# A change to a kernel

A Trainium2 kernel in raw Bass. Each change is traced through the code before it is run; then its result is given, and at the end why.

## The inputs

From the reference program:

~~~python
D_MODEL = 1024
BATCH = 1
SEQ = 512
DEPTH = 2
N_EVEN = (DEPTH + 1) // 2
N_ODD = DEPTH // 2
D_FF = 256 * ((8 * D_MODEL // 3 + 255) // 256)
NORM_EPS = 1e-6
SC_WIDTH = D_MODEL // 2
SC_KERNEL = 3
ATT_HEAD_DIM = 64
ATT_HEADS = D_MODEL // 128
ATT_WIDTH = ATT_HEADS * ATT_HEAD_DIM
IDX_HEADS = D_MODEL // 128
IDX_DIM = ATT_HEAD_DIM
TOPK_MAX = 256
Q_BLOCK = 128
EV_MIX_WIDTH = SC_WIDTH + ATT_WIDTH
EV_PROJ = 3 * SC_WIDTH + 3 * ATT_WIDTH + IDX_HEADS * IDX_DIM + IDX_DIM + IDX_HEADS
DN_HEAD_DIM = 128
DN_HEADS = D_MODEL // 128
DN_WIDTH = DN_HEADS * DN_HEAD_DIM
DN_KERNEL = 4
CHUNK = 64
OD_PROJ = 4 * DN_WIDTH + 2 * DN_HEADS
ROPE_THETA = 500000.0
ROPE_DIM = ATT_HEAD_DIM // 4
kernel_name = "hybrid_conv_dsa_gdn_macaron"
_drawn_inputs = setup_inputs
def setup_inputs(seed: int = 0) -> dict:
    key = jax.random.key(seed)
    ks = jax.random.split(key, 16)
    f32 = jnp.float32
    def nrm(k, shape, fan_in):
        return jax.random.normal(k, shape, f32) * fan_in ** -0.5
    x = jax.random.normal(ks[0], (BATCH, SEQ, D_MODEL), f32)
    positions = jnp.broadcast_to(jnp.arange(SEQ, dtype=jnp.int32), (BATCH, SEQ))
    norm_gain = 1.0 + 0.02 * jax.random.normal(ks[1], (DEPTH, 3, D_MODEL), f32)
    ffn_w_gate = nrm(ks[2], (DEPTH, 2, D_MODEL, D_FF), D_MODEL)
    ffn_w_up = nrm(ks[3], (DEPTH, 2, D_MODEL, D_FF), D_MODEL)
    ffn_w_down = nrm(ks[4], (DEPTH, 2, D_FF, D_MODEL), D_FF)
    ev_w_in = nrm(ks[5], (N_EVEN, D_MODEL, EV_PROJ), D_MODEL)
    ev_conv_w = nrm(ks[6], (N_EVEN, SC_KERNEL, SC_WIDTH), SC_KERNEL)
    ev_w_out = nrm(ks[7], (N_EVEN, EV_MIX_WIDTH, D_MODEL), EV_MIX_WIDTH)
    od_w_in = nrm(ks[8], (N_ODD, D_MODEL, OD_PROJ), D_MODEL)
    od_conv_w = nrm(ks[9], (N_ODD, DN_KERNEL, 3 * DN_WIDTH), DN_KERNEL)
    od_a_log = jnp.log(jax.random.uniform(ks[10], (N_ODD, DN_HEADS), f32, 1.0, 16.0))
    dt = jnp.exp(jax.random.uniform(ks[11], (N_ODD, DN_HEADS), f32, math.log(1e-3), math.log(1e-1)))
    od_dt_bias = dt + jnp.log(-jnp.expm1(-dt))
    od_o_gain = 1.0 + 0.02 * jax.random.normal(ks[12], (N_ODD, DN_HEAD_DIM), f32)
    od_w_out = nrm(ks[13], (N_ODD, DN_WIDTH, D_MODEL), DN_WIDTH)
    final_gain = 1.0 + 0.02 * jax.random.normal(ks[14], (D_MODEL,), f32)
    return {"x": x, "positions": positions, "norm_gain": norm_gain,
            "ffn_w_gate": ffn_w_gate, "ffn_w_up": ffn_w_up, "ffn_w_down": ffn_w_down,
            "ev_w_in": ev_w_in, "ev_conv_w": ev_conv_w, "ev_w_out": ev_w_out,
            "od_w_in": od_w_in, "od_conv_w": od_conv_w, "od_a_log": od_a_log,
            "od_dt_bias": od_dt_bias, "od_o_gain": od_o_gain, "od_w_out": od_w_out,
            "final_gain": final_gain}
def setup_inputs(seed=0):
    import zlib
    import numpy as np
    out = dict(_drawn_inputs(seed))
    spreads = {}
    factors = {}
    for name, (base, spread) in spreads.items():
        noise = np.random.default_rng([zlib.crc32(name.encode()), seed]).standard_normal(out[name].shape)
        drawn = base * np.exp(spread * noise) if base else spread * noise
        out[name] = __import__('jax').numpy.asarray(drawn.astype(out[name].dtype))
    for name, factor in factors.items():
        out[name] = (out[name] * factor).astype(out[name].dtype)
    return out
~~~

## The kernel

This version passes the check below. Parts that the changes do not touch are left out, as marked.

~~~python
from contextlib import ExitStack
import numpy as np
import concourse.bass as bass
from concourse import mybir
F32 = mybir.dt.float32
F32R = mybir.dt.float32r
I32 = mybir.dt.int32
ALU = mybir.AluOpType
ACT = mybir.ActivationFunctionType
P = 128
D = 1024
T = 512
# ... lines 13 to 19 left out
HEADS = 8
HD = 64
# ... lines 22 to 27 left out
EV_UNITS = [("ik", 0)] + [("iq", m) for m in range(4)] + [("q", m) for m in range(4)] \
    + [(w, m) for m in range(4) for w in "kv"] + [(w, m) for m in range(4) for w in "cxb"]
OD_UNITS = [("ba", 0)] + [(w, h) for h in range(HEADS) for w in "kqv"] + [("z", h) for h in range(HEADS)]
ROPED = ("iq", "k", "q")
TURNED = [u for u, (kind, _) in enumerate(EV_UNITS) if kind == "ik" or kind in ROPED]
FFN_UNITS, FFN_STEPS = 2 * FT + 2 * KT, FT + KT
EV_N, EV_S = FFN_UNITS, FFN_STEPS
# ... lines 35 to 43 left out
EVO0 = EV0 + len(EV_UNITS)
# ... lines 45 to 52 left out
BLK = 16
# ... lines 54 to 56 left out
CONSTS = ["ident", "ones", "tri", "neg_future", "dup", "dup_rot", "block", "block_eye"] + [f"level{l}" for l in UPPER]
# ... lines 58 to 62 left out
PAIRS = HEADS // 2
# ... lines 64 to 68 left out
def ev_extras():
    index, add, top = {}, {}, {}
    for i, pair in enumerate(IDX_ORDER):
        u = IDX_FROM + i // 2
        index[u * KT + IDX_PLACES[i % 2]] = pair
        add[u * KT + ADD_PLACES[i % 2]] = pair
# ... lines 75 to 79 left out
    return index, add, top
POOL_UNIT = 4
ATT_SLOT = 17 * KT + 7
ATT_STEPS = {"logits": 0, "scale": 3, "turn": 7, "values": 11, "mix": 13}
def attention_slots():
    slots = len(EV_UNITS) * KT - ATT_SLOT - max(ATT_STEPS.values())
    out = {}
    for p in range(ATT_PAIRS):
        for step, at in ATT_STEPS.items():
            out.setdefault(ATT_SLOT + p * slots // ATT_PAIRS + at, []).append((step, p))
    for steps in out.values():
        steps.sort(key=lambda e: e[1])
# ... lines 92 to 102 stand in the diff
FIRST = 12
BLK_TILE = 3
SP_BLOCKS, ACT_BLOCKS = range(5), range(5, BLOCKS)
def delta_slots():
    per = 3 * KT
    out = {}
    for g in range(HEADS):
        for behind, chain in ((2, CHAIN2), (1, CHAIN1)):
            for name, at in chain.items():
                slot = SLOT_0[name] if g == 0 and name in SLOT_0 else per * (g + behind) + FIRST + at
# ... lines 113 to 125 left out
IDX_PAIRS, ATT_PAIRS = (TT - 1) * PAIRS, TT * PAIRS
STACKED = 16 * 4
# ... lines 128 to 141 left out
def program(nc, A, out):
    with ExitStack() as ctx:
        def sem(name):
            return ctx.enter_context(nc.semaphore(name))
# ... lines 146 to 156 left out
        silu_g = sb("silu_g", [2, T])
        act_f = sb("act_f", [2, T])
# ... lines 159 to 161 left out
        hf = sb("hf", [2, T])
        const = {name: consts[:, i, :] for i, name in enumerate(CONSTS)}
# ... lines 164 to 182 left out
        part = act_f[:, 1, :]
        ev = Plan()
        emix_hi, emix_lo = ev("emix_hi", [KT, T], F32R), ev("emix_lo", [KT, T], F32R)
        k_dup = ev("k_dup", [HEADS, 2, T], F32R)
        y_f = nc.alloc_sbuf_tensor_at("y_f", [P, 4, T], F32, offset=ev.at)
        cosT, sinT = ev("cosT", [T]), ev("sinT", [T])
        ik_dup = ev("ik_dup", [2, T], F32R)
        vtok = ev("vtok", [TT, 4, P])
        turned_in, swapped = hf[:, 0, :], hf[:, 1, :]
        cbuf, ubuf = ev("cbuf", [T]), sq_acc
# ... lines 193 to 199 stand in the diff
        w_idx = spare[:, 0:TT * HEADS].rearrange("p (t h) -> p t h", t=TT)
        ev_conv = spare[:, TT * HEADS:].rearrange("p (m j) -> p m j", m=4)
        rstd_tok = ev("rstd_tok", [TT])
        rstd_2 = ev("rstd_2", [T])
        top8 = ev("top8", [8])
        soft = ev("soft", [4, 2])
        amax, asum, amax_n, arcp = (soft[:, i, :] for i in range(4))
        def stack(kind, h):
            return (emix_hi, emix_lo)[h % 2][:, (0 if kind == "iq" else 4) + h // 2, :]
# ... lines 209 to 212 left out
        g_b = silu_g[:, 0, :].rearrange("p (t c) -> p t c", t=TT)
# ... lines 214 to 217 left out
        b_low, b_top = od("b_lvl", [2, TT, P]), silu_g[:, 1, :].rearrange("p (t c) -> p t c", t=TT)
        b_lvl = {5: b_low[:, 0], 6: b_low[:, 1], 7: b_top}
        diag = act_f[:, 0, :].rearrange("p (t c) -> p t c", t=TT)
        t_inv = od("t_inv", [TT, P])
        rows, rows_tmp = od("rows", [TT, BLK]), od("rows_tmp", [TT, BLK])
# ... lines 223 to 228 left out
        pre = hf[:, 1, :]
        state, v_new = od("state", [2, P]), od("v_new", [2, P])
        e_last = od("e_last", [3, TT, 1])
        rk2, rk = od("rk2", [TT]), od("rk", [TT])
# ... lines 233 to 237 left out
        alog, dtb = od("alog", [HEADS]), od("dtb", [HEADS])
        od_conv = od("od_conv", [3 * HEADS, 4])
        o_gain = od("o_gain", [1])
        prod = nc.alloc_psum_tensor("prod", [P, 4, T], F32)
        misc = nc.alloc_psum_tensor("misc", [P, 4, T], F32)
# ... lines 243 to 248 stand in the diff
            return ap.rearrange("p (t c) -> p t c", t=TT)
        def diagonal(b):
            p = slice(b * BLK, (b + 1) * BLK)
            return a_mat[p, :, p]
# ... lines 253 to 256 left out
        hi_ready, lo_ready, unit_done, evac = sem("hi_ready"), sem("lo_ready"), sem("unit_done"), sem("evac")
        sq_ready, acc_done, sum_done, rstd_ready = sem("sq_ready"), sem("acc_done"), sem("sum_done"), sem("rstd_ready")
        hhi_ready, h_ready, y_made = sem("hhi_ready"), sem("h_ready"), sem("y_made")
        gate_scaled, silu_done, a_scaled = sem("gate_scaled"), sem("silu_done"), sem("a_scaled")
        ahi_ready, a_ready = sem("ahi_ready"), sem("a_ready")
        act_seq, dve_seq = sem("act_seq"), sem("dve_seq")
# ... lines 263 to 269 stand in the diff
        logit_mm, masked, exp_done = sem("logit_mm"), sem("masked"), sem("exp_done")
        arcp_ready, probs_ready = sem("arcp_ready"), sem("probs_ready")
        rhi_ready, rlo_ready, stacked = sem("rhi_ready"), sem("rlo_ready"), [sem(f"stacked{i}") for i in range(2)]
        att_hi, att_ready = sem("att_hi"), sem("att_ready")
        turned, probsT_ready, pv_done, y_taken = sem("turned"), sem("probsT_ready"), sem("pv_done"), sem("y_taken")
# ... lines 275 to 294 left out
        def tokens(c):
            return slice(c * TOKENS, (c + 1) * TOKENS)
# ... lines 297 to 305 left out
        def _(sp):
            def load(n, src, i=0):
                if n >= 4:
                    sp.wait_ge(lo_ready, n - 3 + 4 * i)
                sp.dma_start(raw[:, n % 4, 0:unit_width(n)], src).then_inc(raw_in[n % 4], 16)
            def ffn_loads(f, first=0):
# ... lines 312 to 314 left out
                with sp.Fori(1, 2 * FT // 4) as i:
                    for u in range(4):
                        row = i * 4 + (row0 + u)
                        sp.wait_ge(lo_ready, i * 4 + (n0 + u - 3))
                        sp.dma_start(raw[:, (n0 + u) % 4, 0:KT * P],
                                     A["w8"][bass.ds(row, 1)].rearrange("a p c -> (a p) c")).then_inc(raw_in[(n0 + u) % 4], 16)
                with sp.Fori(0, 2 * KT // 4) as i:
                    for u in range(4):
                        n = n0 + 2 * FT + u
                        row = i * 4 + (f * 2 * KT + u)
                        sp.wait_ge(lo_ready, i * 4 + (n - 3))
# ... lines 326 to 338 left out
            sp.dma_start(hf[:, 1, :].bitcast(I32), A["pos"].broadcast_to([P, T])).then_inc(ev_in, 16)
            ffn_loads(0, 4)
            for u in range(4):
                load(EV_N + u, A["w8"][EV0 + u])
            sp.wait_ge(evac, FFN_STEPS)
            sp.dma_start(ev_conv, A["ev_conv"]).then_inc(conv_in, 16)
            for u in range(4, len(EV_UNITS) + KT):
                load(EV_N + u, A["w8"][EV0 + u])
                v = u - STACK_LAG
                if 1 <= v < len(EV_UNITS) and EV_UNITS[v][0] in ROPED:
                    kind, m = EV_UNITS[v]
                    i = TURNED.index(v)
# ... lines 351 to 365 stand in the diff
                load(OD_N + u, A["w8"][OD0 + u])
            sp.wait_ge(evac, OD_S)
            sp.dma_start(alog[:], A["alog"].broadcast_to([P, HEADS])).then_inc(od_in, 16)
            sp.dma_start(dtb[:], A["dtb"].broadcast_to([P, HEADS])).then_inc(od_in, 16)
            sp.dma_start(od_conv[:], A["od_conv"]).then_inc(od_in, 16)
            sp.dma_start(o_gain[:], A["o_gain"]).then_inc(od_in, 16)
            for u in range(4, len(OD_UNITS) + KT):
# ... lines 373 to 379 left out
                if u % 3 == 1 and 0 <= g < HEADS:
                    sp.wait_ge(a_made, g + 1)
                    for b in SP_BLOCKS:
                        sp.dma_start(blocks[g, b], diagonal(b)).then_inc(blk_out, 16)
# ... lines 384 to 386 left out
                    for half, landed in ((1, blk_late), (0, blk_early)):
                        sp.dma_start(blk[:, rows_of(half)].rearrange("p k t j -> p (k t j)"),
                                     blocks[g, :, rows_of(half)].rearrange("b k t j -> b (k t j)").unsqueeze(1)
# ... lines 390 to 404 left out
        def _(pe):
            def unit(n, bank, k0, acts, first, last, i=0, between=None, wait_k=None):
                pe.wait_ge(lo_ready, n + 1 + 4 * i)
                tiles_n = unit_width(n) // P
                for k in range(tiles_n):
# ... lines 410 to 416 left out
                    ins = pe.matmul(bank, wl, hi, start=False, stop=last and k == tiles_n - 1)
# ... lines 418 to 430 left out
            def square_sum(r):
# ... lines 432 to 434 left out
                pe.matmul(misc[:, 0, :], const["ones"], sq_acc[:], start=True, stop=True).then_inc(sum_done, 1)
            def very_first_unit(bank):
                for k in range(KT + 2):
                    if k < KT:
                        if k == 0:
                            pe.wait_ge(half_lo, 1)
                        elif k == KT // 2:
                            pe.wait_ge(lo_ready, 1)
# ... lines 443 to 450 left out
            def second_unit(bank):
# ... lines 452 to 458 left out
                pe.wait_ge(lo_ready, 2)
# ... lines 460 to 462 left out
            def first_unit(r, n, bank):
                pe.wait_ge(lo_ready, n + 1)
# ... lines 465 to 474 left out
            def ffn_pe(f):
# ... lines 476 to 493 left out
                for m in range(KT - (f == NFFN - 1)):
                    s = s0 + FT + m
                    bank_free(s)
                    for half in range(2):
                        unit(n0 + 2 * FT + 2 * m + half, prod[:, 2 * (s % 2), :], half * HALF, a_act,
                             half == 0, half == 1,
                             wait_k=(lambda k, half=half: pe.wait_ge(a_ready, FT * f + half * HALF + k + 1))
                             if m == 0 else None)
            def out_pe(n0, s0, order, acts, wait_k):
# ... lines 503 to 516 left out
                pe.wait_ge(lo_ready, n0 + 1)
                part(0, order[:ACCS])
                bank_free(s0 + 1)
                pe.wait_ge(lo_ready, n0 + 2)
# ... lines 521 to 530 left out
            def idx_pe(b, j):
                p = IDX_ORDER.index((b, j))
                if p == 0:
                    pe.wait_ge(rlo_ready, 1)
                elif p >= 2:
                    pe.wait_ge(idx_added, 2 * (p - 1))
                pe.wait_ge(stacked[(j + 1) % 2], STACKED * (j // 2 + 1))
                w = (b + 1) * P
                for e in range(2):
                    for part in range(2):
                        ins = pe.matmul(misc[:, 2 * (p % 2) + e, 0:w], stack("iq", 2 * j + e)[:, b * P:(b + 1) * P],
                                        ik_dup[:, part, 0:w], start=part == 0, stop=part == 1)
                ins.then_inc(idx_mm, 1)
            def ev_side_pe(u):
                kind, m = EV_UNITS[u]
                if kind == "ik":
                    pe.wait_ge(evac, EV_S + 1)
                    pe.wait_ge(rstd_ready, 2)
                    pe.matmul(misc[:, 0, :], const["dup"], turned_in, start=True, stop=True)
                    pe.matmul(misc[:, 1, :], const["dup_rot"], turned_in, start=True, stop=True)
                    for t in range(TT):
                        pe.matmul(misc[:, 2, t * HEADS:(t + 1) * HEADS], turned_in[:, t * P:(t + 1) * P],
                                  const["ident"][:, HD:HD + HEADS], start=True, stop=True)
                    for t in range(TT):
                        at = TT * HEADS + t
                        ins = pe.matmul(misc[:, 2, at:at + 1], rstd[:, t * P:(t + 1) * P], const["ident"][:, 0:1],
                                        start=True, stop=True)
                    ins.then_inc(rot_done, 1)
                elif kind == "v":
                    pe.wait_ge(evac, EV_S + u + 1)
                    pe.wait_ge(v_taken, m)
                    for t in range(TT):
                        ins = pe.transpose(v_turned[:, t * P:(t + 1) * P], probsT[:, m % 2, t, :], const["ident"])
                    ins.then_inc(rot_done, 1)
            def att_logits(p):
                b, j = p // PAIRS, p % PAIRS
                if p == 0:
                    pe.wait_ge(roped, len(TURNED))
                    pe.wait_ge(v_taken, 4)
# ... lines 570 to 578 stand in the diff
                        ins = pe.matmul(prod[:, 1 + 2 * e, 0:w], stack("q", 2 * j + e)[:, b * P:(b + 1) * P],
                                        k_dup[:, 2 * j + e, part, 0:w], start=part == 0, stop=part == 1)
                ins.then_inc(logit_mm, 1)
            def att_turn(p):
                b = p // PAIRS
# ... lines 584 to 588 left out
                for e in range(2):
                    for c in range(b + 1):
                        ins = pe.transpose(misc[:, 1 + e, c * P:(c + 1) * P], probs[p % 2][:, e, c * P:(c + 1) * P],
                                           const["ident"])
                ins.then_inc(turned, 1)
            def att_pv(p):
                b, j = p // PAIRS, p % PAIRS
# ... lines 596 to 602 left out
            def att_pe(step, q):
                if step == "logits":
                    att_logits(q)
                elif step == "turn":
# ... lines 607 to 609 left out
            for u in range(len(EV_UNITS)):
                s = EV_S + u
                bank_free(s)
                if u == 0:
                    first_unit(1, EV_N, prod[:, 2 * (s % 2), :])
                    continue
# ... lines 616 to 624 left out
                unit(EV_N + u, prod[:, 2 * (s % 2), :], 0, h_act, True, True, between=between)
# ... lines 626 to 655 left out
            def stage_pe(g, name):
# ... lines 657 to 733 left out
                elif name == "osum":
                    pe.wait_ge(o_sq, g + 1)
                    pe.wait_ge(a_made, min(g + 3, HEADS))
                    pe.matmul(misc[:, 0, :], const["ones"], sq_acc[:], start=True, stop=True).then_inc(o_sum, 1)
# ... lines 738 to 762 left out
            for c in range(2):
                bank = prod[:, 2 * (s_last % 2) + c, 0:TOKENS]
                for half in range(2):
                    n = n_last + half
                    pe.wait_ge(lo_ready, n + 1)
# ... lines 768 to 779 left out
        def _(act):
            seq = [0]
            def link(ins):
                seq[0] += 1
                ins.then_inc(act_seq, 1)
                act.wait_ge(act_seq, seq[0])
            def split(n, i=0):
# ... lines 787 to 792 left out
                act.activation(w_hi[:, n % 2, 0:w], raw[:, n % 4, 0:w], ACT.Copy).then_inc(hi_ready, 1)
# ... lines 794 to 811 left out
            def ffn_act(f):
                n0, s0 = FFN_AT[f]
                def pair(i, tail=False, peeled=False):
                    for u in range(4):
# ... lines 816 to 823 left out
                        if u % 2 == 1:
# ... lines 825 to 827 left out
                            act.activation(dst, act_f[:, s % 2, :], ACT.Copy).then_inc(ahi_ready, 1)
                        else:
                            act.wait_ge(gate_scaled, FT * f + u // 2 + 1 + 2 * sem_i)
                            act.activation(silu_g[:, s % 2, :], silu_g[:, s % 2, :], ACT.Silu).then_inc(silu_done, 1)
# ... lines 832 to 844 left out
            def half_split(n, half):
                a = slice(half * HALF0, (half + 1) * HALF0)
                act.wait_ge((half_in[n], raw_in[n])[half], 16)
                act.activation(w_hi[:, n, a], raw[:, n, a], ACT.Copy).then_inc((half_hi, hi_ready)[half], 1)
# ... lines 849 to 868 left out
            for i in range(2):
                act.activation((sinT, cosT)[i][:], hf[:, i, :], ACT.Sin).then_inc(trig_ready, 1)
# ... lines 871 to 882 left out
            def v_act(v, k):
                m = EV_UNITS[v][1]
                if k == 0:
                    act.wait_ge(unit_done, EV_N + v + 1)
# ... lines 887 to 889 left out
                    act.activation(probsT[:, m % 2].rearrange("p t c -> p (t c)"), prod[:, 2 * ((EV_S + v) % 2), :], ACT.Copy).then_inc(evac, 1)
                elif k == 5:
                    act.wait_ge(rot_done, m + 2)
                    for t in range(TT):
                        ins = act.activation(vtok[:, t, m, :], v_turned[:, t * P:(t + 1) * P], ACT.Copy,
                                             scale=rstd_tok[:, t:t + 1])
                    ins.then_inc(v_taken, 1)
            def att_act(step, p):
                b, j = p // PAIRS, p % PAIRS
                w = (b + 1) * P
                if step == "logits":
# ... lines 901 to 903 left out
                    for e in range(2):
                        ins = act.activation(probs[p % 2][:, e, 0:w], relu_s[:, e, 0:w], ACT.Exp, bias=amax_n[:, e:e + 1],
                                             accum_out=asum[:, e:e + 1])
                    ins.then_inc(exp_done, 1)
                elif step == "scale":
                    act.wait_ge(arcp_ready, p + 1)
                    for e in range(2):
                        probs_e = probs[p % 2][:, e, 0:w]
                        ins = act.activation(probs_e, probs_e, ACT.Copy, scale=arcp[:, e:e + 1])
                    ins.then_inc(probs_ready, 1)
                elif step == "turn":
# ... lines 915 to 917 left out
                    act.activation(probsT[:].rearrange("p e t c -> p e (t c)")[:, :, 0:w], misc[:, 1:3, 0:w], ACT.Copy)\
                        .then_inc(probsT_ready, 1)
                elif step == "values":
                    act.wait_ge(pv_done, p + 1)
                    for e in range(2):
                        r = slice(HD * e, HD * e + HD)
                        ins = act.activation(y_f[r, j, b * P:(b + 1) * P], misc[r, 3, e * P:(e + 1) * P], ACT.Copy)
                    ins.then_inc(y_taken, 1)
                    if b == TT - 1:
                        act.wait_ge(y_taken, p + 1)
                        act.activation(emix_hi[:, 4 + j, :], y_f[:, j, :], ACT.Copy).then_inc(att_hi, 1)
            for u in range(1, len(EV_UNITS) + 1):
                kind, m = EV_UNITS[u - 1]
                for k in range(KT):
# ... lines 932 to 935 left out
                    if k == 0 and u > 1:
                        split(EV_N + u + 1)
                    if k == 1 and kind in ROPED:
                        swap_act(TURNED.index(u - 1))
                    if k == 3 and kind == "b":
                        act.wait_ge(y_conv, m + 1)
                        act.activation(emix_hi[:, m, :], conv_in_p, ACT.Copy).then_inc(emhi, 1)
                    if u * KT + k in index_at:
                        idx_act(*index_at[u * KT + k])
                    if k == KT - 1 and (kind == "ik" or kind in ROPED):
# ... lines 946 to 953 stand in the diff
            ffn_act(1)
            ffn_act(2)
            split(OD_N + 2)
            norm(4)
            def prep_act(j):
                if j == 4:
# ... lines 960 to 962 left out
                    link(act.activation(gt1[:], gt1[:], ACT.Exp, scale=-1.0))
                    link(act.activation(gt1[:], gt1[:], ACT.Ln, bias=1.0))
# ... lines 965 to 970 left out
            def stage_act(g, name):
                i = g % 2
                if name == "spread" and g == 0:
                    act.wait_ge(g_ready, 1)
                    act.activation(g_b[:], g_tok[:, :, 0:1].broadcast_to([P, TT, P]), ACT.Copy).then_inc(gb_ready, 1)
                    act.preload_act_table_set(SILU)
                elif name == "decay":
# ... lines 978 to 992 left out
                elif name == "mask":
# ... lines 994 to 1000 left out
                    act.activation(e_last[:, g % 3], e_row[:, :, P - 1:P], ACT.Copy)
                elif name == "blocks":
                    act.wait_ge(a_made, g + 1)
                    for b in ACT_BLOCKS:
                        act.dma_start(blocks[g, b], diagonal(b)).then_inc(blk_out, 16)
                elif name == "rk":
# ... lines 1007 to 1010 left out
                    act.activation(rk[:], rk[:], ACT.Exp, scale=0.5).then_inc(rk_ready, 1)
# ... lines 1012 to 1017 left out
                elif name == "turn":
                    act.wait_ge(t_turned, g + 1)
                    act.activation(u_inv[:, i], M[1], ACT.Copy).then_inc(tu_ready, 1)
                elif name[0] == "y":
                    l = int(name[1:])
                    act.wait_ge(y_mm, UP * g + l - LOW)
                    act.activation(half_blocks(y_lvl[:], l, 1), half_blocks(M[3], l, 1), ACT.Copy).then_inc(y_ready, 1)
                    if l > LOW + 1:
                        act.wait_ge(t_mm, TM * g + 2 * (l - LOW) - 2)
                        tm, tt = (half_blocks(m, l - 1, 0) for m in (t_inv[:], M[1]))
                        act.activation(tm, tt, ACT.Copy).then_inc(tu_ready, 1)
# ... lines 1029 to 1034 left out
                elif name == "orstd":
# ... lines 1036 to 1038 left out
                    act.activation(act_f[:, 1, :], act_f[:, 1, :], ACT.Exp, scale=-0.5).then_inc(o_rstd, 1)
            for u in range(1, len(OD_UNITS) + 1):
                kind, h = OD_UNITS[u - 1]
                dst = conv_dst(kind, h)
                for k in range(KT):
# ... lines 1044 to 1049 left out
                    if k == 2 and kind == "z":
                        act.wait_ge(evac, OD_S + u)
                        act.activation(hf[:, h % 2, :], hf[:, h % 2, :], ACT.Silu).then_inc(act_done, 1)
                    if k == 5 and kind == "z":
                        act.wait_ge(gated, h + 1)
                        act.activation(omix_hi[:, h, :], act_f[:, 0, :], ACT.Copy).then_inc(ohi, 1)
                    if k == 1 and kind in "qkv":
                        act.wait_ge(evac, OD_S + u)
                        act.activation(dst, pre, ACT.Copy, scale=od_conv[:, conv_channel(kind, h), 3:4]).then_inc(tap_done, 1)
# ... lines 1059 to 1077 left out
        def _(dve):
            seq = [0]
            def link(ins):
                seq[0] += 1
                ins.then_inc(dve_seq, 1)
                dve.wait_ge(dve_seq, seq[0])
            def split(n, i=0):
# ... lines 1085 to 1088 left out
                dve.tensor_tensor(w_lo[:, n % 2, 0:w], raw[:, n % 4, 0:w], w_hi[:, n % 2, 0:w].bitcast(F32),
                                  ALU.subtract).then_inc(lo_ready, 1)
            def lo(r, m):
                dve.wait_ge(hhi_ready, 8 * r + m + 1)
                dve.scalar_tensor_tensor(h_lo[:, m, :], x[:, m, :], gains[:, r, m:m + 1], h_hi[:, m, :].bitcast(F32),
                                         ALU.mult, ALU.subtract).then_inc(h_ready, 1)
# ... lines 1095 to 1118 left out
            def add_later_squares():
# ... lines 1120 to 1124 left out
                dve.tensor_tensor(sq_acc[:], sq_acc[:], part, ALU.add).then_inc(acc_done, KT // 2)
            def ffn_dve(f):
                n0, s0 = FFN_AT[f]
                def pair(i, tail=False, head=False):
                    for u in range(4):
# ... lines 1130 to 1140 left out
                        if u % 2 == 0:
# ... lines 1142 to 1144 left out
                            dve.tensor_tensor(silu_g[:, s % 2, :], prod[:, 2 * (s % 2), :], rstd[:], ALU.mult)\
                                .then_inc(gate_scaled, 1)
                        else:
                            dve.wait_ge(silu_done, j + 1 + 2 * sem_i)
                            dve.wait_ge(unit_done, n + 1 + 4 * sem_i)
                            dve.tensor_tensor(act_f[:, s % 2, :], silu_g[:, s % 2, :], prod[:, 2 * (s % 2) + 1, :],
                                              ALU.mult).then_inc(evac, 1)
                            dve.wait_ge(evac, s + 1 + 2 * sem_i)
                            dve.tensor_tensor(act_f[:, s % 2, :], act_f[:, s % 2, :], rstd[:], ALU.mult)\
# ... lines 1154 to 1160 left out
                            dve.tensor_tensor(dst, act_f[:, s % 2, :], hi.bitcast(F32), ALU.subtract)\
                                .then_inc(a_ready, 1)
                            dve.wait_ge(a_ready, j + 1 + 2 * sem_i)
                if f == 0:
                    pair(0, head=True)
                with dve.Fori(0 if f else 1, FT // 2 - 1) as i:
                    pair(i)
                pair(0, tail=True)
                for m in range(KT):
                    for half in range(2):
                        split(n0 + 2 * FT + 2 * m + half + 2)
# ... lines 1172 to 1183 left out
            for k in range(2):
                a = slice(k * HALF0, (k + 1) * HALF0)
                dve.wait_ge((half_hi, hi_ready)[k], 1)
                ins = dve.tensor_tensor(w_lo[:, 0, a], raw[:, 0, a], w_hi[:, 0, a].bitcast(F32), ALU.subtract)
                ins.then_inc((half_lo, lo_ready)[k], 1)
# ... lines 1189 to 1192 left out
            def idx_dve(b, j):
                p, w = IDX_ORDER.index((b, j)), (b + 1) * P
                sc = score[b][:, 0:w]
                dve.wait_ge(relu_done, p + 1)
                for e in range(2):
# ... lines 1198 to 1211 stand in the diff
                link(dve.match_replace(sc, top8[:], sc, MARK))
                if rnd == ROUNDS - 1:
                    link(dve.tensor_scalar(sc, sc, SPLIT, NEG, ALU.is_gt, ALU.mult))
            def ev_side_dve(u):
                kind, m = EV_UNITS[u]
                if kind == "ik":
                    dve.wait_ge(rot_done, 1)
                    dve.wait_ge(trig_ready, 2)
                    dve.tensor_scalar(spare[:, 0:TT * HEADS], misc[:, 2, 0:TT * HEADS],
                                      float((HEADS * HD) ** -0.5), None, ALU.mult)
                    dve.tensor_copy(rstd_tok[:], misc[:, 2, TT * HEADS:TT * HEADS + TT])
                    dve.tensor_tensor(ubuf[:], misc[:, 1, :], sinT[:], ALU.mult)
                    ik = split_hl[0][:, 1, :]
                    link(dve.tensor_tensor(ik, misc[:, 0, :], cosT[:], ALU.mult))
                    dve.tensor_tensor(ik, ik, ubuf[:], ALU.add).then_inc(roped, 1)
                    link(dve.tensor_tensor(cosT[:], cosT[:], rstd[:], ALU.mult))
# ... lines 1228 to 1235 stand in the diff
                    dve.wait_ge(evac, EV_S + u + 1)
                    dve.tensor_tensor(split_hl[i % 2][:, 1, :], with_cos, swapped, ALU.add).then_inc(roped, 1)
            def att_dve(step, p):
                b, j = p // PAIRS, p % PAIRS
                w = (b + 1) * P
                if step == "logits":
# ... lines 1242 to 1244 left out
                    mask = score[b][:, 0:w] if b else const["neg_future"]
                    for e in range(2):
                        ins = dve.tensor_tensor_reduce(relu_s[:, e, 0:w], prod[:, 1 + 2 * e, 0:w], mask, HD ** -0.5,
                                                       NEG, ALU.add, ALU.max, amax[:, e:e + 1])
                    link(ins)
# ... lines 1250 to 1253 left out
                elif step == "mix" and b == TT - 1:
                    dve.wait_ge(att_hi, j + 1)
                    dve.tensor_tensor(emix_lo[:, 4 + j, :], y_f[:, j, :], emix_hi[:, 4 + j, :].bitcast(F32), ALU.subtract)\
                        .then_inc(att_ready, 1)
            def ev_finish(u, k):
                kind, m = EV_UNITS[u]
                bank = prod[:, 2 * ((EV_S + u) % 2), :]
                if k == 0 and kind != "v":
                    dve.wait_ge(unit_done, EV_N + u + 1)
# ... lines 1263 to 1267 left out
                    elif kind in ROPED:
# ... lines 1269 to 1271 left out
                        dve.wait_ge(roped, TURNED.index(u))
# ... lines 1273 to 1281 left out
                elif k == 1:
                    if u + 2 < POOL_UNIT:
                        split(EV_N + u + 2)
                elif kind == "x" and k == 2:
# ... lines 1286 to 1288 left out
                    link(dve.tensor_scalar(cbuf[:], conv_in_p, ev_conv[:, m, 2:3], None, ALU.mult))
# ... lines 1290 to 1312 left out
            dve.wait_ge(lo_ready, EVO_N + 2)
# ... lines 1314 to 1355 left out
            def stage_dve(g, name):
# ... lines 1357 to 1378 left out
                elif name == "cv":
                    dve.wait_ge(rk_ready, g + 1)
                    dve.tensor_tensor(v_col[:, :, g], rk[:], beta[:, :, g], ALU.mult).then_inc(v_col_ready, 1)
# ... lines 1382 to 1388 left out
                elif name in ("t5", "t6", "t7"):
# ... lines 1390 to 1392 left out
                    dve.tensor_tensor(u, u, du, ALU.subtract).then_inc(tu_ready, 1)
# ... lines 1394 to 1397 left out
                elif name[:2] == "ks":
                    t = int(name[2:])
                    dve.wait_ge(ks_mm, (TT - 1) * g + t)
                    dve.scalar_tensor_tensor(resid[:, t % 2, :], X[1][:, t, :], s_col[:, t, g:g + 1], v_beta[:, i, t, :],
                                             ALU.mult, ALU.add).then_inc(resid_ready, 1)
                elif name[:2] == "st":
# ... lines 1404 to 1407 left out
                    else:
                        dve.wait_ge(state_ready, (TT - 1) * g + t)
                        dve.scalar_tensor_tensor(state[:, (t + 1) % 2, :], state[:, t % 2, :], e_last[:, g % 3, t, :],
                                                 X[1][:, t, :], ALU.mult, ALU.add).then_inc(state_ready, 1)
                elif name == "osquare":
# ... lines 1413 to 1415 left out
                    dve.tensor_tensor(sq_acc[:], sq[:, 0, :], sq[:, 1, :], ALU.add).then_inc(o_sq, 1)
# ... lines 1417 to 1420 left out
            def od_finish(u, k):
# ... lines 1422 to 1432 left out
                elif kind == "z" and k == 4:
                    dve.wait_ge(act_done, 3 * HEADS + h + 1)
                    dve.wait_ge(on_ready, h + 1)
                    dve.tensor_tensor(act_f[:, 0, :], hf[:, h % 2, :], o_n[:, h, :], ALU.mult).then_inc(gated, 1)
# ... lines 1437 to 1467 left out
            for c in range(2):
                x_c = x[:, KT - 1, tokens(c)]
                dve.wait_ge(last_unit, c + 1)
                dve.scalar_tensor_tensor(x_c, prod[:, bank + c, 0:TOKENS], 0.5, x_c, ALU.mult, ALU.add).then_inc(last_x, 1)
# ... lines 1472 to 1480 left out
        def _(pool):
            def same(m):
                return m.unsqueeze(1).broadcast_to([P, TT, P])
            def mask(l):
                pool.tensor_tensor(b_lvl[l], a_mat[:], same(const[f"level{l}"]), ALU.mult).then_inc(b_made, 1)
            def add_squares(r):
                for m in range(1, KT - (r == 6)):
# ... lines 1488 to 1491 left out
                    pool.tensor_tensor(sq_acc[:], a, sq[:, m % 2, :], ALU.add).then_inc(acc_done, 1)
                    pool.wait_ge(acc_done, ACCS * r + m)
            for m in range(1, KT // 2):
                pool.wait_ge(sq_ready, m + 1)
                a = sq0[:, 0, :] if m == 1 else sq_acc[:]
                pool.tensor_tensor(sq_acc[:], a, sq0[:, m, :], ALU.add).then_inc(acc_done, 1)
# ... lines 1498 to 1503 left out
            for u in range(1, len(EV_UNITS) + 1):
                n, v = u + 1, u - 1
                if n >= POOL_UNIT:
                    if n == POOL_UNIT:
                        pool.wait_ge(lo_ready, EV_N + n)
                    pool.wait_ge(hi_ready, EV_N + n + 1)
                    w = slice(0, KT * P)
                    pool.tensor_tensor(w_lo[:, (EV_N + n) % 2, w], raw[:, (EV_N + n) % 4, w],
                                       w_hi[:, (EV_N + n) % 2, w].bitcast(F32), ALU.subtract).then_inc(lo_ready, 1)
                if EV_UNITS[v][0] == "ik":
                    pool.wait_ge(rhi_ready, 1)
                    pool.tensor_tensor(ik_dup[:, 1, :], split_hl[0][:, 1, :], ik_dup[:, 0, :].bitcast(F32), ALU.subtract)\
                        .then_inc(rlo_ready, 1)
                elif EV_UNITS[v][0] in ROPED:
# ... lines 1518 to 1525 stand in the diff
                if name == "tri":
                    pool.wait_ge(dec_exp, g + 1)
                    if g >= 2:
                        pool.wait_ge(gram_used, 2 * (g - 1))
                    pool.tensor_tensor(dec_t[:, g % 2], dec[:], same(const["tri"]), ALU.mult).then_inc(dec_ready, 1)
                elif name in ("lvl5", "lvl6", "lvl7"):
# ... lines 1532 to 1535 left out
                    mask(l)
                    if l == LEVELS - 1:
                        pool.tensor_copy(rows[:], const["block_eye"][:, 0:BLK].unsqueeze(1).broadcast_to([P, TT, BLK]))\
                            .then_inc(rows_seq, 1)
                elif name == "qdec":
# ... lines 1541 to 1546 left out
                elif name == "rows":
                    pool.wait_ge(blk_late, 16 * (g + 1))
                    seq = (2 * BLK - 1) * g + 1
                    for k in range(BLK - 1, 0, -1):
# ... lines 1551 to 1553 left out
                        pool.tensor_tensor(rows_tmp[:, :, 0:k], blk[:, k, :, 0:k],
                                           rows[:, :, k:k + 1].broadcast_to([P, TT, k]), ALU.mult).then_inc(rows_seq, 1)
                        pool.wait_ge(rows_seq, seq + 1)
                        pool.tensor_tensor(rows[:, :, 0:k], rows[:, :, 0:k], rows_tmp[:, :, 0:k], ALU.subtract)\
# ... lines 1558 to 1562 left out
                    pool.tensor_tensor(t_inv[:].rearrange("p t (b j) -> p t b j", j=BLK),
                                       rows[:].unsqueeze(2).broadcast_to([P, TT, BLOCKS, BLK]),
                                       same(const["block"]).rearrange("p t (b j) -> p t b j", j=BLK), ALU.mult)\
# ... lines 1566 to 1571 left out
def shape_constants():
    i, j = np.indices((P, P))
    rot = np.zeros((P, P), np.float32)
    for n in range(HD // 8):
        rot[8 * n + 1, 8 * n] = rot[8 * n, 8 * n + 1] = -1.0
    c = {
        "block": i // BLK == j // BLK, "block_eye": i % BLK == j,
        "ident": i == j, "ones": np.ones((P, P)), "tri": i <= j, "neg_future": np.where(j > i, NEG, 0.0),
        "dup": (i == j % HD) & (i < HD),
# ... lines 1581 to 1585 left out
    return np.ascontiguousarray(np.stack([np.asarray(c[n], np.float32) for n in CONSTS], axis=1))
# ... lines 1587 to 1591 left out
def head_order():
    half, order = HD // 8, np.zeros(HD, np.int64)
# ... lines 1594 to 1606 left out
        at = 0
# ... lines 1608 to 1624 left out
    at = {"b": 0, "c": T, "x": 2 * T, "q": 3 * T, "k": 4 * T, "v": 5 * T, "iq": 6 * T}
    for u, (kind, m) in enumerate(EV_UNITS):
        w8[EV0 + u] = unit(ev_in, [(7 * T, HD + HEADS)] if kind == "ik" else [(at[kind] + m * P, P)])
    at = {"q": 0, "k": D, "v": 2 * D, "z": 3 * D}
    for u, (kind, h) in enumerate(OD_UNITS):
# ... lines 1630 to 1652 left out
~~~

## The check

Each version is built for the chip and then run in the instruction-level simulator with its race detector on. The run must end, and the outputs must be finite and agree with the reference within bounds. A version can fail by a data race, a semaphore race, a deadlock, NaN or inf, wrong values, a read of memory that it has not written, or a refusal by the build. The simulator fills memory that was never written with NaN and refuses most reads of bytes that still belong to an earlier tile. The race detector takes semaphore waits and drains, with what follows from them, as order. Queue order serves between TensorE's matmuls and transposes, except in the row-tile case below; on another engine it does not order a compute instruction's write after an earlier compute instruction's read, whatever the distance. It also counts as data races, when nothing orders them, two engines on one PSUM bank and 32-partition quadrant, reads included; two matmuls from different row tiles of one tiling mode into one bank and quadrant; and two Pool instructions in which different Q7 cores both read or both write the same 16 partitions, the cores being counted from each operand's start partition. A wait on an engine's compute instruction covers its earlier compute instructions. Most reads of SBUF or PSUM bytes last written under another tensor's name are refused, padding included.

## Change 1, to the kernel above

~~~diff
--- before.py
+++ after.py
@@ -92,11 +92,11 @@
     return out
 STACK_LAG = 5
 CHAIN1 = {"spread": -22, "decay": -18, "mask": -17, "tri": -15, "kk": -14, "amat": -13, "blocks": -11, "lvl5": -9,
-          "qdec": -6, "lvl6": -5, "rows": -4, "rk": 4, "cv": 5, "gram": 6, "intra": 8, "kdec": 9, "lvl7": 6, "turn": 12, "y5": 14, "t5": 16,
+          "qdec": -6, "lvl6": -5, "rows": -4, "rk": 4, "cv": 5, "gram": 6, "intra": 8, "kdec": 14, "lvl7": 6, "turn": 12, "y5": 14, "t5": 16,
           "y6": 18, "t6": 20, "y7": 22, "t7": 24}
 CHAIN2 = {"new0": 2, "st0": 4, "ks1": 6, "new1": 8, "st1": 10, "ks2": 12, "new2": 14, "st2": 16, "ks3": 18, "new3": 20,
           "out": 22, "osquare": 23, "osum": 26, "orstd": 28, "fin": 31}
-SLOT_0 = {"spread": 10, "decay": 14, "mask": 15, "tri": 16, "kk": 14, "amat": 17, "blocks": 18, "lvl5": 19, "qdec": 22, "lvl6": 23,
+SLOT_0 = {"spread": 10, "decay": 14, "mask": 15, "tri": 16, "kk": 14, "amat": 17, "blocks": 18, "lvl5": 19, "qdec": 22, "lvl6": 20,
           "lvl7": 25, "rows": 24}
 TAP_SLOTS = (2, 3, 4)
 SILU_SLOT = {"k": 5, "q": 5, "v": 7}
@@ -193,7 +193,7 @@
         score3 = ev("score3", [T])
         score = {1: raw[:, 0, KT * P:KT * P + 2 * P], 2: raw[:, 1, KT * P:KT * P + 3 * P], 3: score3[:]}
         relu_s = sq
-        probs = (hf, silu_g)
+        probs = (hf, act_f)
         split_hl = (silu_g, act_f)
         probsT = ev("probsT", [2, TT, P])
         spare = raw[:, 2, KT * P:KT * P + TT * HEADS + 12]
@@ -243,6 +243,8 @@
         with_cos, v_turned, conv_in_p = prod[:, 3, :], prod[:, 1, :], misc[:, 0, :]
         blocks = nc.dram_tensor("blocks", (HEADS, BLOCKS, BLK, TT, BLK), F32).ap()
         g_rows = nc.dram_tensor("g_rows", (HEADS, TT, P), F32).ap()
+        def rows_of_head(e):
+            return slice(HD * e, HD * e + HD)
         def rows_of(half):
             return slice(half * BLK // 2, (half + 1) * BLK // 2)
         def tiles(ap):
@@ -263,7 +265,7 @@
         ev_in, conv_in, od_in = sem("ev_in"), sem("conv_in"), sem("od_in")
         ang_ready, trig_ready = sem("ang_ready"), sem("trig_ready")
         rot_done, roped = sem("rot_done"), sem("roped")
-        v_taken = sem("v_taken")
+        v_taken, k_stacked = sem("v_taken"), [sem(f"k_stacked{i}") for i in range(2)]
         sine_ready, swap_in, swap_zero, r2_ready = sem("sine_ready"), sem("swap_in"), sem("swap_zero"), sem("r2_ready")
         idx_mm, relu_done, idx_added = sem("idx_mm"), sem("relu_done"), sem("idx_added")
         y_conv, emhi, emix_ready = sem("y_conv"), sem("emhi"), sem("emix_ready")
@@ -351,15 +353,14 @@
                     pair = split_hl[i % 2]
                     sp.wait_ge(rlo_ready, i + 1)
                     for e in range(2):
-                        rows_e = slice(HD * e, HD * e + HD)
+                        rows_e, h = rows_of_head(e), 2 * m + e
+                        if kind == "k":
+                            sp.dma_start(k_dup[rows_of_head(1 - e), h].bitcast(F32), k_dup[rows_e, h].bitcast(F32))\
+                                .then_inc(k_stacked[m % 2], 16)
+                            continue
                         for half in range(2):
-                            rows_h = slice(HD * half, HD * half + HD)
-                            if kind == "k":
-                                sp.dma_start(k_dup[rows_h, 2 * m + e].bitcast(F32), pair[rows_e, :, :])\
-                                    .then_inc(stacked[i % 2], 16)
-                            else:
-                                sp.dma_start(stack(kind, 2 * m + e)[rows_h].bitcast(F32), pair[rows_e, half, :])\
-                                    .then_inc(stacked[i % 2], 16)
+                            sp.dma_start(stack(kind, h)[rows_of_head(half)].bitcast(F32), pair[rows_e, half, :])\
+                                .then_inc(stacked[i % 2], 16)
             ffn_loads(1)
             ffn_loads(2)
             for u in range(4):
@@ -570,9 +571,11 @@
                 else:
                     pe.wait_ge(masked, p)
                 if p < 2:
-                    pe.wait_ge(stacked[1 - p], (5, 6)[p] * STACKED)
-                elif p == 2:
-                    pe.wait_ge(stacked[1], 6 * STACKED)
+                    pe.wait_ge(stacked[1 - p], 4 * STACKED)
+                if p == 1:
+                    pe.wait_ge(rlo_ready, len(TURNED))
+                if p < PAIRS:
+                    pe.wait_ge(k_stacked[j % 2], 32 * (j // 2 + 1))
                 w = (b + 1) * P
                 for e in range(2):
                     for part in range(2):
@@ -946,8 +949,14 @@
                         i = TURNED.index(u - 1)
                         act.wait_ge(roped, i + 1)
                         pair = split_hl[i % 2]
-                        hi_of = ik_dup[:, 0, :] if kind == "ik" else pair[:, 0, :].bitcast(F32R)
-                        act.activation(hi_of, pair[:, 1, :], ACT.Copy).then_inc(rhi_ready, 1)
+                        if kind == "k":
+                            for e in range(2):
+                                own = rows_of_head(e)
+                                ins = act.activation(k_dup[own, 2 * m + e, 0, :], pair[own, 1, :], ACT.Copy)
+                        else:
+                            hi_of = ik_dup[:, 0, :] if kind == "ik" else pair[:, 0, :].bitcast(F32R)
+                            ins = act.activation(hi_of, pair[:, 1, :], ACT.Copy)
+                        ins.then_inc(rhi_ready, 1)
             for m in range(KT):
                 split(EVO_N + m + 2)
                 tile(2, m, evac, EVO_S + m + 1)
@@ -1198,14 +1207,13 @@
                     wcol = w_idx[:, b, 2 * j + e:2 * j + e + 1]
                     rel = misc[:, 2 * (p % 2) + e, 0:w]
                     if j == 0 and e == 0:
-                        ins = dve.tensor_scalar(sc, rel, wcol, None, ALU.mult)
+                        dve.tensor_scalar(sc[:, 0:b * P], rel[:, 0:b * P], wcol, None, ALU.mult)
+                        ins = dve.scalar_tensor_tensor(sc[:, b * P:w], rel[:, b * P:w], wcol, const["neg_future"],
+                                                       ALU.mult, ALU.add)
                     else:
                         ins = dve.scalar_tensor_tensor(sc, rel, wcol, sc, ALU.mult, ALU.add)
                     ins.then_inc(idx_added, 1)
                     dve.wait_ge(idx_added, 2 * p + e + 1)
-                if j == PAIRS - 1:
-                    last = score[b][:, b * P:w]
-                    link(dve.tensor_tensor(last, last, const["neg_future"], ALU.add))
             def top_dve(b, rnd):
                 sc = score[b][:, 0:(b + 1) * P]
                 link(dve.max(top8[:], sc))
@@ -1228,8 +1236,8 @@
                     link(dve.tensor_tensor(sinT[:], sinT[:], rstd[:], ALU.mult))
                 elif kind in ROPED:
                     i = TURNED.index(u)
-                    if i == 2:
-                        dve.wait_ge(rlo_ready, 1)
+                    if i == 2 or i > 10:
+                        dve.wait_ge(rlo_ready, i - 1)
                     elif i > 2:
                         dve.wait_ge(stacked[i % 2], STACKED * ((i - 1) // 2))
                     dve.wait_ge(swap_in, 32 * i)
@@ -1518,8 +1526,17 @@
                     i = TURNED.index(v)
                     pool.wait_ge(rhi_ready, i + 1)
                     pair = split_hl[i % 2]
-                    pool.tensor_tensor(pair[:, 1, :].bitcast(F32R), pair[:, 1, :], pair[:, 0, :], ALU.subtract)\
-                        .then_inc(rlo_ready, 1)
+                    if EV_UNITS[v][0] == "k":
+                        pool.wait_ge(lo_ready, EV_N + n + 1)
+                        for e in range(2):
+                            own, h = rows_of_head(e), 2 * EV_UNITS[v][1] + e
+                            ins = pool.tensor_tensor(k_dup[own, h, 1, :], pair[own, 1, :],
+                                                     k_dup[own, h, 0, :].bitcast(F32), ALU.subtract)
+                    else:
+                        ins = pool.tensor_tensor(pair[:, 1, :].bitcast(F32R), pair[:, 1, :], pair[:, 0, :], ALU.subtract)
+                    ins.then_inc(rlo_ready, 1)
+                    if EV_UNITS[v][0] == "k":
+                        pool.wait_ge(rlo_ready, i + 1)
             for r in (2, 3, 4):
                 add_squares(r)
             def stage_pool(g, name):
~~~

### Trace

1. The hunks, in order:
   - a. `CHAIN1`: `kdec` goes from 9 to 14. `SLOT_0`: `lvl6` goes from 23 to 20.
   - b. `probs` becomes `(hf, act_f)` instead of `(hf, silu_g)`.
   - c. A helper `rows_of_head(e)` is added.
   - d. Two semaphores `k_stacked[0..1]` are added.
   - e. SP: for `k` units, one DMA per head copies `k_dup` rows of half e to half 1-e (both parts) and increments `k_stacked[m % 2]`. `iq` and `q` keep `stacked`.
   - f. `att_logits`: the wait counts change, with new waits on `rlo_ready` and `k_stacked`.
   - g. ACT writes the high part of `k` into `k_dup[own, 2m+e, 0]`.
   - h. DVE `idx_dve`: the future mask is folded into the first term.
   - i. DVE: `if i == 2 or i > 10` waits on `rlo_ready` at i-1.
   - j. Pool writes the low part into `k_dup[own, h, 1]`, with two extra waits.

2. Slots. At g=0, `lvl5` is at 19, `lvl6` now at 20, `qdec` at 22, `rows` at 24, `lvl7` at 25. The order of the masks, and so of `b_made`, is unchanged, and `amat` at 17 still precedes. `kdec` for head g moves from slot 24(g+1)+21 to 24(g+1)+26; `st0` in CHAIN2 is at 24(g+2)+16, still later. The body of `kdec` and the waits of `lvl6` are left out, so neither can be closed further.

3. Turned units. `EV_UNITS` is ik 0, iq 1-4, q 5-8, then k at 9, 11, 13, 15 with v between. `TURNED` therefore has 13 entries: i=1..4 iq, 5..8 q, 9..12 k (m=0..3). `split_hl[i % 2]` is silu_g for even i, act_f for odd.

4. Can `probs[1]` = act_f be overwritten while still a pair? Its last pair use is i=11. The first write is the exp of p=1, which comes after the logits of p=1, and there PE executes `pe.wait_ge(rlo_ready, len(TURNED))`, 13. Pool's increment for i=11 follows its reads, and Pool itself waited for ACT's `rhi_ready`. The q DMAs out of act_f end at i=7, covered by `stacked[1]` at 4 * 64 for p=0. silu_g is no longer touched by attention.

5. The reuse of a pair on DVE. i=9 takes the elif: `stacked[1]` at 64*4, from i=1, 3, 5, 7. i=10: `stacked[0]` at 64*4, from i=2, 4, 6, 8. i=11 waits `rlo_ready` 10, so Pool has finished i=9; i=12 waits 11, for i=10. Since k is no longer sent from the pair by DMA, ACT and Pool are its only readers, and both are inside that count. These waits do not mention `k_stacked`.

6. Writes to `k_dup`. ACT and Pool each write partitions 0-63 of head 2m and 64-127 of head 2m+1, operands on matching partitions, all in SBUF. Pool's low part reads `k_dup[own, h, 0]` after `rhi_ready` i+1. A Pool operand starting at 64 puts other Q7 cores on those partitions; the neighbours are fenced by `pool.wait_ge(lo_ready, EV_N + n + 1)` before and `pool.wait_ge(rlo_ready, i + 1)` after. The two e trips are on disjoint halves. For v=15, n=17, and Pool itself made that `lo_ready` count, so no self-deadlock. SP reads the own rows after `rlo_ready` i+1 and fills the other half.

7. `idx_dve`. For b in 1..3 the first 128b columns take the product, and the last 128 take `rel * wcol + neg_future`: one PSUM input, one SBUF input. The unincremented first instruction is covered by the increment of the second, followed by the wait on `idx_added`. Later terms add onto about NEG, as before in another order. The removed `link` ordered the mask write before `top_dve`; the last `idx_added` wait now does that.

8. PE counts. p=0 waits `stacked[1]` at 256 (all odd q units) and p=1 `stacked[0]` at 256 (all even ones). For p=0..3, j=p, and the wait is `k_stacked[j % 2]` at 32*(j//2+1): j=0 wants 32 of [0], j=1 32 of [1], j=2 64 of [0], j=3 64 of [1]. SP issues two DMAs of 16 per m: m=0 and 2 on [0], 1 and 3 on [1]. Every total is reachable. With 29 units, p=3 falls at slot 143+14=157, in unit 19, and SP's m=3 comes after load 20, which needs only unit 16 to be split: no cycle.

9. Can the 32 on `k_stacked[0]` be met by other increments than those of m=0? The candidates are four DMAs: m=0, e=0 and 1, then m=2, e=0 and 1. SP issues m=0 at u=14 and m=2 at u=18. Before m=2 it waits `rlo_ready` 12 and the load's `lo_ready`. `rlo_ready` 12 comes from Pool at i=11, which follows DVE's i=11, which waits `rlo_ready` 10 and `swap_in`. None of these follows the completion of the m=0 copies.

10. The earlier form had that order: DVE waited on `stacked[i % 2]` for i-2 before it wrote the pair for i, so the DMAs of i were issued only after those of i-2 had landed. Line `if i == 2 or i > 10` removes it for i=11 and 12, and no other printed wait reads `k_stacked` before PE. PE's p=0 wait does not hold SP's m=2 copies back either.

11. Does the one SP queue close it? The Trainium skill's DMA page says completion is not FIFO per issuing engine, and that two in-flight DMAs sharing a semaphore can let a wait pass early. So 16 from m=0 plus 16 from m=2, or both from m=2, can meet 32 while a copy for head 0 or 1 is outstanding. `k_stacked[1]` has the same fault with m=1 and m=3. The waits of 64 are totals and sound.

12. Weighing: the pair reuse, Pool fences, index mask and PE totals hold. The fault is in the increment order of `k_stacked`, which no schedule orders by a wait, though the issues lie four units apart, so the values would usually be right. The forecast is a semaphore race at the first `k_stacked` wait; the remaining doubt is whether the detector counts same-queue DMAs as ordered, and the unseen `kdec` code.

Verdict before the run: it fails with a semaphore race (chance of passing: 27 in 100).

### Result

The version passed the check. It also gave the right result on a Trainium2 chip.

## Why change 1 passed

A near version failed with a data race:

~~~text
RaceCondition: Serialization hazard (Pool instruction with Q7 core 4 reading SBUF partitions 64-79 then Pool instruction with Q7 core 0 reading SBUF partitions 64-79): the earlier instruction is Pool instruction #34 and engine Pool is only synchronized with Pool instructions through #32 when the current instruction issues; two Q7 cores both reading, or both writing, the same 16 SBUF partitions at the same time can corrupt data and hang the Pool engine (seen on trn2 hardware). Make the Pool engine wait for the earlier instruction's completion before it issues the current one.
Earlier instruction:
[cut]
~~~

From that version to this one:

~~~diff
--- before.py
+++ after.py
@@ -1528,4 +1528,5 @@
                     pair = split_hl[i % 2]
                     if EV_UNITS[v][0] == "k":
+                        pool.wait_ge(lo_ready, EV_N + n + 1)
                         for e in range(2):
                             own, h = rows_of_head(e), 2 * EV_UNITS[v][1] + e
@@ -1535,4 +1536,6 @@
                         ins = pool.tensor_tensor(pair[:, 1, :].bitcast(F32R), pair[:, 1, :], pair[:, 0, :], ALU.subtract)
                     ins.then_inc(rlo_ready, 1)
+                    if EV_UNITS[v][0] == "k":
+                        pool.wait_ge(rlo_ready, i + 1)
             for r in (2, 3, 4):
                 add_squares(r)
~~~

The near version's message has core 4, then core 0, reading partitions 64-79. Core 4 means an operand starting at 0 and wider than 64 partitions, likely the full-width split into `w_lo`. Core 0 means an operand starting at 64, the e=1 trip of the `k` branch. The deciding rule, from the message: two Q7 cores may not both read the same 16 partitions unless the Pool engine has waited for the earlier instruction. The added `pool.wait_ge(lo_ready, EV_N + n + 1)` waits for that split. The added `pool.wait_ge(rlo_ready, i + 1)` covers the mirror pair, e=1 followed by the next full-width operation; that line alone was not run. The e=0 and e=1 trips share no partitions.

The doubted `k_stacked` counts also hold. SP issues the m=2 copies after `rlo_ready` 12, which Pool gives at u=14, n=15, after `pool.wait_ge(hi_ready, EV_N + n + 1)`. That needs unit 15's load, which SP issued after the m=0 copies. By the Trainium skill's DMA page each engine's semaphore increment lands only after its earlier writes, and a 128-partition load uses all 16 engines, so the m=0 copies and their counts have landed. For m=3 the same holds through unit 17's load. Whether the detector reasons this way is not shown.

The trace in hindsight. Step 9 went wrong: "None of these follows the completion of the m=0 copies." It followed `rlo_ready` 12 back to DVE only and did not list what Pool waits for earlier in the same iteration. At v=13, u is 14 and n is 15; the printed `pool.wait_ge(hi_ready, EV_N + n + 1)` stands before the `k` branch, and SP's `load(EV_N + u, A["w8"][EV0 + u])` for u=15 comes after the m=0 copies of u=14. That ACT's split waits for the load is not printed, but it reads `raw`.

Step 11 then took from the DMA page that completion is not FIFO and that a shared semaphore is risky, without the strongly ordered increment on each engine. That ordering makes a later 16-engine load's full count follow the earlier copies. Step 10 was right that `stacked`'s direct order is gone and that no other printed wait reads `k_stacked` before PE, but it missed that the loads still give that order. Step 12's "which no schedule orders by a wait" repeats the error of step 9. Step 6 had the Pool fences right, and they are what the near version lacked.

To carry over. When DMAs two rounds apart share a semaphore, trace the second round's issue back through every wait its producers pass, including loads issued after the first round on the same queue and on all 16 engines. When a full-width Pool operation is followed by one starting at partition 64, check for a completion wait between them, and again before the next full-width one.
